# A change to a kernel

A Trainium2 kernel in Tile. Each change is traced through the code before it is run; then its result is given, and at the end why.

## The inputs

From the reference program:

~~~python
D_MODEL = 2048
BATCH = 1
SEQ = 256
DEPTH = 1
CHUNK = 64
D_MIX = D_MODEL
D_CONV = D_MIX // 2
D_SSM = D_MIX - D_CONV
CONV_WIDTH = 31
SSM_GROUP = 16
SSM_GROUPS = D_SSM // SSM_GROUP
SSM_STATE = 64
N_MEM = 256
MEM_HEADS = 4
MEM_HEAD_DIM = D_MODEL // MEM_HEADS
PEER_HEADS = 8
PEER_KEYS = 128
PEER_EXPERTS = PEER_KEYS * PEER_KEYS
PEER_DKEY = 128
PEER_HALF = PEER_DKEY // 2
PEER_TOPK = 16
PEER_BLOCK = 128
EPS = 1e-6
kernel_name = "hybrid_conv_s5_peer_memxattn"
F32 = jnp.float32
~~~

The reference program's inputs, by name, type and shape:

~~~text
x: float32 [1, 256, 2048]
mem: float32 [1, 256, 2048]
norm_mix_g: float32 [1, 2048]
w_in: float32 [1, 2048, 3072]
conv_w: float32 [1, 31, 1024]
conv_b: float32 [1, 1024]
conv_ln_g: float32 [1, 1024]
conv_ln_b: float32 [1, 1024]
ssm_lam_re: float32 [1, 64, 64]
ssm_lam_im: float32 [1, 64, 64]
ssm_log_dt: float32 [1, 64]
ssm_b_re: float32 [1, 64, 64, 16]
ssm_b_im: float32 [1, 64, 64, 16]
ssm_c_re: float32 [1, 64, 16, 64]
ssm_c_im: float32 [1, 64, 16, 64]
ssm_d: float32 [1, 1024]
ssm_glu_w: float32 [1, 1024, 1024]
grp_norm_conv_g: float32 [1, 1024]
grp_norm_ssm_g: float32 [1, 1024]
w_out: float32 [1, 2048, 2048]
norm_mem_g: float32 [1, 2048]
mem_norm_g: float32 [1, 2048]
w_q_mem: float32 [1, 2048, 2048]
w_kv_mem: float32 [1, 2048, 4096]
w_o_mem: float32 [1, 2048, 2048]
norm_ffn_g: float32 [1, 2048]
peer_w_q: float32 [1, 2048, 1024]
peer_keys: float32 [1, 8, 2, 128, 64]
peer_u: float32 [1, 16384, 2048]
peer_v: float32 [1, 16384, 2048]
final_norm_g: float32 [2048]
~~~

## The kernel

This version passes the check below. Parts that the changes do not touch are left out, as marked.

~~~python
import math
from contextlib import ExitStack
import concourse.bass as bass
import concourse.tile as tile
from concourse import mybir
from concourse.masks import make_identity
from concourse._compat import with_exitstack
F32 = mybir.dt.float32
F32R = mybir.dt.float32r
BF16 = mybir.dt.bfloat16
I32 = mybir.dt.int32
U32 = mybir.dt.uint32
AF = mybir.ActivationFunctionType
ALU = mybir.AluOpType
AX = mybir.AxisListType
PSUM = bass.MemoryType.PSUM
DRAM = bass.MemoryType.DRAM
P = 128
T = 256
NTT = T // P
D = 2048
KT = D // P
CH = 1024
CQ = CH // P
CW = 31
PAD = CW - 1
KG = 2
AHEAD = 500
S5_AHEAD = 700
NPAIR = 32
NS = 64
NH = 4
HD = D // NH
PH = 8
TOPK = 16
NSLOT = PH * TOPK
NB = 128
EPS = 1e-6
MAGIC = 12582912.0
TWO_PI_HI = 6.28125
TWO_PI_LO = 2.0 * math.pi - 6.28125
NEG = -3.0e38
GATHER_BUFS = 5
KD = 6
DU = KD * P
DG = D - DU
GROUPS = ((1, 1, 2, 2, 2), (2, 2, 2, 2))
GC = 576
GU = 64
DC = D - GC
COLS = [slice(c, min(c + 512, DC)) for c in range(0, DC, 512)]
NCH = len(COLS)
VG_BUFS = 6
VR_BUFS = 4
LRB = 4
NWHOLE = 1
POOL_M = 0
W_IN, W_K, W_V = True, True, True
TAIL_AT = 110
ROUTE_RATE = 2.9
DENSE_RATE = 1.0
BUILD_RATE = 2.9
R_X = "APAV"
R_BY = ("PAAA", "PAVPAPVA")
@with_exitstack
def trunk(ctx, tc, a, out, dbg=None):
    nc = tc.nc
    V, S, G, PE, SY = nc.vector, nc.scalar, nc.gpsimd, nc.tensor, nc.sync
    def bc(ap, shape):
        return ap.to_broadcast(shape)
    consts = ctx.enter_context(tc.tile_pool(name="consts", bufs=1))
    small = ctx.enter_context(tc.tile_pool(name="small", bufs=4))
    dram = ctx.enter_context(tc.tile_pool(name="dram", bufs=1, space=DRAM))
    ident = consts.tile([P, P], F32, name="ident")
    make_identity(nc, ident)
    ones = consts.tile([P, P], F32, name="ones")
    V.memset(ones, 1.0 / CH)
    eps_t = consts.tile([P, 1], F32, name="eps_t")
    V.memset(eps_t, EPS)
    iota = consts.tile([P, T], F32, name="iota")
    G.iota(iota.bitcast(I32), pattern=[[1, T]], base=0, channel_multiplier=0)
    V.tensor_copy(iota, iota.bitcast(I32))
    identb = consts.tile([P, P], BF16, name="identb")
    V.tensor_copy(identb, ident)
    negp = consts.tile([P, 1], F32, name="negp")
    G.iota(negp.bitcast(I32), pattern=[[0, 1]], base=0, channel_multiplier=-1)
    V.tensor_copy(negp, negp.bitcast(I32))
    h_dram = dram.tile([T, D], F32, name="h_dram")
    def split(hi, lo, src):
        S.copy(hi, src)
        V.tensor_sub(lo, src, hi.bitcast(F32))
    def row_bcast(vec):
        return bass.AP(tensor=vec.tensor, offset=vec.offset, ap=[[0, P], [1, D]])
    def rstd_of(dst, ssq, n):
        S.activation(dst, ssq, AF.Sqrt, bias=eps_t[: dst.shape[0]], scale=1.0 / n)
        V.reciprocal(dst, dst)
    def row_rstd(ssq, name):
        r = consts.tile([P, NTT], F32, name=name)
        V.tensor_reduce(r, ssq, axis=AX.X, op=ALU.add)
        rstd_of(r, r, D)
        return r
    wbx = ctx.enter_context(ExitStack())
    uctx = ctx.enter_context(ExitStack())
    with ExitStack() as wctx:
        atx = wctx.enter_context(ExitStack())
        wp = wctx.enter_context(tc.tile_pool(name="wp", bufs=3, side="right"))
        at = atx.enter_context(tc.tile_pool(name="at", bufs=1))
        psm = wctx.enter_context(tc.tile_pool(name="psm", bufs=3, space=PSUM))
        pst = wctx.enter_context(tc.tile_pool(name="pst", bufs=2, space=PSUM))
        def act_tiles(pool=None):
            pool = pool or at
            hi = [pool.tile([P, 4, T], F32R, name=f"aT_hi{j}") for j in range(KT // 4)]
            lo = [pool.tile([P, 4, T], F32R, name=f"aT_lo{j}") for j in range(KT // 4)]
            return hi, lo
        def whole_matmuls(ps, x, raw, j, begin, end, rows_out):
            for i in range(KG):
                k = (j - (KT // KG - NWHOLE)) * KG + i
                first, last = begin and i == 0, end and i == KG - 1
                if rows_out:
                    for tt in range(NTT):
                        PE.matmul(ps[tt], x[:, k, tt * P:(tt + 1) * P], raw[:, i, :], start=first, stop=last)
                else:
                    for cb in range(4):
                        PE.matmul(ps[cb // 2][:, cb % 2, :], raw[:, i, cb * P:(cb + 1) * P], x[:, k, :],
                                  start=first and cb % 2 == 0, stop=last and cb % 2 == 1, skip_group_check=True)
        def linear(x, w, c0, ncol, evac, rows_out, kt=KT, korder=None, pool_lo=False, ahead=AHEAD, whole=None):
            xh, xl = x
            js = korder or range(kt // KG)
            for n, c in enumerate(range(c0, c0 + ncol, 512)):
                ps = [psm.tile([P, 512] if rows_out else [P, 2, T], F32, name="mm", tag="mm") for _ in range(2)]
                for m, j in enumerate(js):
                    with tc.high_priority(offset=ahead):
                        raw = wp.tile([P, KG, 512], F32, name="w_raw", bufs=5)
                        SY.dma_start(raw, w[j * KG * P:(j + 1) * KG * P, c:c + 512].rearrange("(k p) c -> p k c", p=P))
                        full = whole is not None and j >= kt // KG - NWHOLE
                        if full:
                            whole_matmuls(ps, whole, raw, j, m == 0, m == len(js) - 1, rows_out)
                            continue
                        hi = wp.tile([P, KG, 512], F32R, name="w_hi")
                        lo = wp.tile([P, KG, 512], F32R, name="w_lo")
                        S.copy(hi, raw)
                        if pool_lo and m % 2 == POOL_M:
                            G.tensor_sub(raw, raw, hi.bitcast(F32))
                            S.copy(lo, raw)
                        else:
                            V.tensor_sub(lo, raw, hi.bitcast(F32))
                    for i in range(KG):
                        k = j * KG + i
                        first, last = m == 0 and i == 0, m == len(js) - 1 and i == KG - 1
                        ah, al = xh[k // 4][:, k % 4, :], xl[k // 4][:, k % 4, :]
                        if rows_out:
                            for tt in range(NTT):
                                o = ps[tt]
                                ts = slice(tt * P, (tt + 1) * P)
                                PE.matmul(o, ah[:, ts], hi[:, i, :], start=first, stop=False)
                                PE.matmul(o, ah[:, ts], lo[:, i, :], start=False, stop=False)
                                PE.matmul(o, al[:, ts], hi[:, i, :], start=False, stop=last)
                        else:
                            for cb in range(4):
                                o = ps[cb // 2][:, cb % 2, :]
                                wh = hi[:, i, cb * P:(cb + 1) * P]
                                wl = lo[:, i, cb * P:(cb + 1) * P]
                                PE.matmul(o, wh, ah, start=first and cb % 2 == 0, stop=False, skip_group_check=True)
                                PE.matmul(o, wh, al, start=False, stop=False, skip_group_check=True)
                                PE.matmul(o, wl, ah, start=False, stop=last and cb % 2 == 1, skip_group_check=True)
                for half in range(2):
                    evac(n, half, ps[half])
                yield n
        def run(g):
            for _ in g:
                pass
        h1_dram = dram.tile([P, NTT, D], F32, name="h1_dram")
        k_dram = dram.tile([P, KT, T], F32, name="k_dram")
        v_dram = dram.tile([P, NTT, D], F32, name="v_dram")
        with ExitStack() as mctx:
            rows = mctx.enter_context(tc.tile_pool(name="rows", bufs=1))
            mp = mctx.enter_context(tc.tile_pool(name="mp", bufs=1))
            s5w = mctx.enter_context(tc.tile_pool(name="s5w", bufs=2))
            psb = mctx.enter_context(tc.tile_pool(name="psb", bufs=1, space=PSUM))
            def load_norm(src, gain, name):
                ssq = consts.tile([P, NTT, 4], F32, name=f"ssq_{name}")
                x = act_tiles()
                xw = mp.tile([P, NWHOLE * KG, T], F32, name="x_whole")
                for n in range(4):
                    cs_ = slice(512 * n, 512 * n + 512)
                    xc = rows.tile([P, NTT, 512], F32, name="xc", bufs=2)
                    SY.dma_start(xc, src[:, cs_].rearrange("(t p) d -> p t d", p=P))
                    gb = rows.tile([P, 512], F32, name="gb", bufs=2)
                    SY.dma_start(gb, row_bcast(gain)[:, cs_])
                    for tt in range(NTT):
                        junk = rows.tile([P, 512], F32, name="sqj")
                        S.activation(junk, xc[:, tt, :], AF.Square, accum_out=ssq[:, tt, n:n + 1])
                    V.tensor_mul(xc, xc, bc(gb[:, None, :], [P, NTT, 512]))
                    for tt in range(NTT):
                        pt = pst.tile([P, 4, P], F32, name="pt", tag="pt")
                        for i in range(4):
                            PE.transpose(pt[:, i, :], xc[:, tt, i * P:(i + 1) * P], ident)
                        ts = slice(tt * P, (tt + 1) * P)
                        split(x[0][n][:, :, ts], x[1][n][:, :, ts], pt)
                        k0 = max(KT - NWHOLE * KG - 4 * n, 0)
# ... lines 201 to 203 left out
                r8 = small.tile([P, NTT], F32, name="r8")
                V.tensor_scalar(r8, r, float(CH), None, op0=ALU.mult)
                dg = mp.tile([P, NTT, P], F32, name="dg", bufs=1)
                pr = pst.tile([P, T], F32, name="pr", tag="pt")
                for tt in range(NTT):
                    V.tensor_scalar(dg[:, tt, :], ident, r8[:, tt:tt + 1], None, op0=ALU.mult)
                    PE.matmul(pr[:, tt * P:(tt + 1) * P], ones, dg[:, tt, :], start=tt == 0, stop=tt == 1,
                              skip_group_check=True)
                rb = mp.tile([P, T], F32, name="rstd_bc")
                V.tensor_copy(rb, pr)
                return x, xw, r, rb
            def scaled(dst, ps, rb):
                S.copy(dst, ps)
                G.tensor_mul(dst, dst, bc(rb[:, None, :], [P, 2, T]))
            xT, xW, _, rbx = load_norm(a["x"], a["norm_mix_g"], "x")
            uT = mp.tile([P, CQ, T], F32, name="uT")
            run(linear(xT, a["w_in"], 2 * CH, CH, lambda n, half, ps: V.tensor_mul(
                uT[:, 4 * n + 2 * half:4 * n + 2 * half + 2, :], ps, bc(rbx[:, None, :], [P, 2, T])), False, ahead=0))
            lamr = rows.tile([NPAIR, P], F32, name="lamr", tag="gb", bufs=2)
            SY.dma_start(lamr, a["ssm_lam_re"].rearrange("(j w) p -> j (w p)", w=2))
            lami = rows.tile([NPAIR, P], F32, name="lami", tag="gb", bufs=2)
            SY.dma_start(lami, a["ssm_lam_im"].rearrange("(j w) p -> j (w p)", w=2))
            ldt = mp.tile([NPAIR, 2], F32, name="ldt")
            SY.dma_start(ldt, a["ssm_log_dt"].rearrange("(j w) -> j w", w=2))
            dtt = mp.tile([NPAIR, 2], F32, name="dtt")
            S.activation(dtt, ldt, AF.Exp)
            pack = mp.tile([NPAIR, 4, P], F32, name="pack")
            dtb = bc(dtt[:, :, None], [NPAIR, 2, NS])
            V.tensor_copy(pack[:, 0, :], lamr)
            V.tensor_copy(pack[:, 1, :], lami)
# ... lines 234 to 237 left out
            ptp = pst.tile([P, 4, P], F32, name="pt", tag="pt")
            for i in range(4):
                PE.transpose(ptp[:, i, :NPAIR], pack[:, i, :], ident[:NPAIR, :NPAIR])
            lam = mp.tile([P, 4, NPAIR], F32, name="lam")
            V.tensor_copy(lam, ptp[:, :, :NPAIR])
            lr, li, er, ei = (lam[:, i, :] for i in range(4))
            sc = mp.tile([P, 16, NPAIR], F32, name="sc")
            def s(i):
                return sc[:, i, :]
            rad = mp.tile([P, NPAIR], F32, name="rad")
# ... lines 248 to 254 left out
            fh = mp.tile([P, NPAIR], F32R, name="fh")
            S.copy(fh, s(2))
            fl = mp.tile([P, NPAIR], F32, name="fl")
            V.tensor_sub(fl, s(2), fh.bitcast(F32))
            S.activation(s(3), s(2), AF.Sin, scale=6.283185)
            S.activation(s(4), s(2), AF.Sin, scale=math.pi)
            V.tensor_mul(s(5), s(4), s(4))
            V.tensor_scalar(s(5), s(5), -2.0, 1.0, op0=ALU.mult, op1=ALU.add)
# ... lines 263 to 278 left out
            BT = [mp.tile([P, 2, CQ, P], F32R, name=f"BT{i}") for i in range(2)]
            CT = mp.tile([P, 2, CQ, P], F32, name="CT")
            for half in range(2):
                js = slice(half * 16, half * 16 + 16)
                braw = rows.tile([P, 2, 16, 16], F32, name="braw", tag="xc", bufs=2)
                for i, nm in enumerate(("ssm_b_re", "ssm_b_im")):
                    SY.dma_start(braw[:, i], a[nm].rearrange("(j w) p h -> (w p) j h", w=2)[:, js, :])
                bbd = rows.tile([P, 2, 16, 2, 16], F32, name="bbd", tag="xc", bufs=2)
                V.memset(bbd, 0.0)
                tb = rows.tile([P, 2, 16, 16], F32, name="tb", tag="sqj")
                for i, (u, v, op) in enumerate(((cr, ci, ALU.subtract), (ci, cr, ALU.add))):
                    V.tensor_mul(tb[:, 0], braw[:, 0], bc(u[:, js, None], [P, 16, 16]))
                    V.tensor_mul(tb[:, 1], braw[:, 1], bc(v[:, js, None], [P, 16, 16]))
                    for w in range(2):
                        ws = slice(w * NS, (w + 1) * NS)
                        V.tensor_tensor(bbd[ws, i, :, w, :], tb[ws, 0], tb[ws, 1], op=op)
                for i in range(2):
                    pt = pst.tile([P, 4, P], F32, name="pt", tag="pt")
# ... lines 297 to 300 left out
            par_i = mp.tile([P, 1], I32, name="par_i")
            G.iota(par_i, pattern=[[0, 1]], base=0, channel_multiplier=1)
            V.tensor_scalar(par_i, par_i, 4, 1, op0=ALU.logical_shift_right, op1=ALU.bitwise_and)
            par = mp.tile([P, 2], F32, name="par")
            V.tensor_copy(par[:, 1:2], par_i)
            V.tensor_scalar(par[:, 0:1], par[:, 1:2], -1.0, 1.0, op0=ALU.mult, op1=ALU.add)
            for i, nm in enumerate(("ssm_c_re", "ssm_c_im")):
                craw = rows.tile([P, CQ, NS], F32, name="craw", tag="xc", bufs=2)
                SY.dma_start(craw, a[nm].rearrange("(q g) h p -> (g h) q p", q=CQ))
                cbd = rows.tile([P, CQ, 2, NS], F32, name="cbd", tag="xc", bufs=2)
# ... lines 311 to 313 left out
                for hh in range(2):
                    pt = pst.tile([P, 4, P], F32, name="pt", tag="pt")
                    for q in range(4):
                        PE.transpose(pt[:, q, :], cbd[:, hh * 4 + q].rearrange("p w s -> p (w s)"), ident)
                    S.copy(CT[:, i, hh * 4:hh * 4 + 4, :], pt)
            vecs = mp.tile([6 * CQ, P], F32, name="vecs")
            for i, nm in enumerate(("conv_b", "conv_ln_g", "conv_ln_b", "grp_norm_conv_g", "grp_norm_ssm_g",
                                    "ssm_d")):
                SY.dma_start(vecs[i * CQ:(i + 1) * CQ, :], a[nm].rearrange("(q p) -> q p", p=P))
            cw = rows.tile([CW, CH], F32, name="cw", tag="xc", bufs=2)
            SY.dma_start(cw, a["conv_w"])
            pt = pst.tile([P, 4, P], F32, name="pt", tag="pt")
            PE.transpose(pt[:, 0, :6 * CQ], vecs, ident[:6 * CQ, :6 * CQ])
            colv = mp.tile([P, 6, CQ], F32, name="colv")
            V.tensor_copy(colv.rearrange("p a q -> p (a q)"), pt[:, 0, :6 * CQ])
            cwT = mp.tile([P, CQ, CW], F32, name="cwT")
            for hh in range(2):
                pt = pst.tile([P, 4, P], F32, name="pt", tag="pt")
                for q in range(4):
                    qq = hh * 4 + q
                    PE.transpose(pt[:, q, :CW], cw[:, qq * P:(qq + 1) * P], ident[:CW, :CW])
                V.tensor_copy(cwT[:, hh * 4:hh * 4 + 4, :], pt[:, :, :CW])
            iot_c = mp.tile([P, T], F32, name="iot_c")
            V.tensor_scalar(iot_c, iota, -float(P), None, op0=ALU.add)
            cpad = mp.tile([P, CQ, PAD + T], F32, name="cpad")
            V.memset(cpad[:, :, :PAD], 0.0)
            def ev_a(n):
                return lambda _, half, ps: scaled(cpad[:, 4 * n + 2 * half:4 * n + 2 * half + 2, PAD:], ps, rbx)
            def ev_g(n):
                def f(_, half, ps):
                    sg = s5w.tile([P, 2, T], F32, name="sg", tag="sg")
                    scaled(sg, ps, rbx)
                    S.activation(sg, sg, AF.Sigmoid)
                    o = cpad[:, 4 * n + 2 * half:4 * n + 2 * half + 2, PAD:]
                    V.tensor_mul(o, o, sg)
                return f
            def s5_tables(q):
                shp = [P, 4, T]
                v = sn = s5w.tile(shp, F32, name="sn")
                w = s5w.tile(shp, F32, name="ph_w", bufs=1)
                n = cs = s5w.tile(shp, F32, name="cs")
                for i in range(4):
                    S.activation(v[:, i, :], iot_c, AF.Copy, scale=fh.bitcast(F32)[:, 4 * q + i:4 * q + i + 1])
                    S.activation(w[:, i, :], iot_c, AF.Copy, scale=fl[:, 4 * q + i:4 * q + i + 1])
                G.tensor_add(n, v, w)
                G.tensor_scalar(n, n, 1.0, MAGIC, op0=ALU.mult, op1=ALU.add)
# ... lines 360 to 362 left out
                V.tensor_scalar(v, v, 0.5, -0.5, op0=ALU.min, op1=ALU.max)
                S.activation(cs, v, AF.Sin, scale=math.pi)
                S.activation(sn, v, AF.Sin, scale=6.283185)
                S.activation(cs, cs, AF.Square, scale=math.sqrt(2.0))
                S.activation(cs, cs, AF.Copy, scale=-1.0, bias=1.0)
                return sn, cs
            def s5_body(q, tables):
                sn, cs = tables
                shp = [P, 4, T]
                zr = s5w.tile(shp, F32, name="zr", tag="s5a")
                zi = s5w.tile(shp, F32, name="zi", tag="s5b")
                t1 = s5w.tile(shp, F32, name="t1", tag="s5c", bufs=1)
                t2 = s5w.tile(shp, F32, name="t2", tag="s5d", bufs=1)
                uh, ul = (s5w.tile([P, T], F32R, name=nm, bufs=1) for nm in ("uh", "ul"))
                split(uh, ul, uT[:, q, :])
                for hh in range(2):
                    hs = slice(2 * hh, 2 * hh + 2)
                    bu = psb.tile([P, 2, 2, T], F32, name="bu")
                    for i in range(2):
                        for jj in range(2):
                            jl = 2 * hh + jj
                            ps = slice(32 * jl, 32 * jl + 32)
                            for b, x, st, sp in ((0, uh, True, False), (0, ul, False, False), (1, uh, False, True)):
                                PE.matmul(bu[:, jj, i, :], BT[b][ps, i, q, :], x[ps, :], start=st, stop=sp)
                    V.tensor_mul(zr[:, hs], bu[:, :, 0], cs[:, hs])
# ... lines 388 to 397 left out
                t3 = s5w.tile(shp, F32, name="t3", tag="s5c", bufs=1)
                t4 = s5w.tile(shp, F32, name="t4", tag="s5d", bufs=1)
# ... lines 400 to 403 left out
                yp = psb.tile([P, T], F32, name="yp")
# ... lines 405 to 411 left out
            def s5_next():
                q = s5["q"]
                if q < CQ:
                  with tc.high_priority(offset=S5_AHEAD):
                    now = s5["tables"]
                    s5["tables"] = s5_tables(q + 1) if q + 1 < CQ else None
                    s5_body(q, now)
                    s5["q"] = q + 1
# ... lines 420 to 425 left out
            def ev_k(n, half, ps):
                t = s5w.tile([P, 2, T], F32, name="kv_ev", tag="sg")
                scaled(t, ps, rbm)
                SY.dma_start(k_dram[:, 4 * n + 2 * half:4 * n + 2 * half + 2, :], t)
            def ev_v(n, tt, ps):
                t = s5w.tile([P, 512], F32, name="kv_ev", tag="sg")
                S.activation(t, ps, AF.Copy, scale=rstd_e[:, tt:tt + 1])
                SY.dma_start(v_dram[:, tt, 512 * n:512 * n + 512], t)
            for _ in linear(memT, a["w_kv_mem"], 0, D, ev_k, False, pool_lo=True, whole=memW if W_K else None):
                s5_next()
            kv_v = linear(memT, a["w_kv_mem"], D, D, ev_v, True, pool_lo=True, whole=memW if W_V else None)
            run(kv_v)
            for j in range(2):
                z = uT[:, 4 * j:4 * j + 4, :]
                S.activation(z, z, AF.Gelu_apprx_tanh)
            def chan_sum(parts):
                ps = pst.tile([P, T], F32, name="chs", tag="pt")
                for q in range(CQ):
                    PE.matmul(ps, ones, parts[q // 4][:, q % 4, :], start=q == 0, stop=q == CQ - 1)
                return ps
            def squares(src):
                out = []
                for j in range(2):
                    t = s5w.tile([P, 4, T], F32, name="sqh", tag="s5b")
                    S.activation(t, src[:, 4 * j:4 * j + 4, :], AF.Square)
                    out.append(t)
                return out
            def chan_rstd(ps):
                r = mp.tile([P, T], F32, name="ch_r", bufs=2)
                S.activation(r, ps, AF.Sqrt, bias=eps_t, scale=1.0)
                V.reciprocal(r, r)
                return r
            def group_norm(src, col, hi, lo):
                r = chan_rstd(chan_sum(squares(src)))
                for j in range(2):
                    for q in range(4 * j, 4 * j + 4):
                        V.scalar_tensor_tensor(src[:, q, :], src[:, q, :], colv[:, col, q:q + 1], r, op0=ALU.mult,
                                               op1=ALU.mult)
                    split(hi[j], lo[j], src[:, 4 * j:4 * j + 4, :])
            zs = ([s5w.tile([P, 4, T], F32R, name="zh", tag="sn") for _ in range(2)],
                  [s5w.tile([P, 4, T], F32R, name="zl", tag="cs") for _ in range(2)])
            for j in range(2):
                split(zs[0][j], zs[1][j], uT[:, 4 * j:4 * j + 4, :])
            def ev_glu(n, half, ps):
                sg = s5w.tile([P, 2, T], F32, name="sg", tag="sg")
                S.activation(sg, ps, AF.Sigmoid)
                o = uT[:, 4 * n + 2 * half:4 * n + 2 * half + 2, :]
                V.tensor_mul(o, o, sg)
# ... lines 474 to 476 left out
            def ev_half(n, tt, ps):
                t = rows.tile([P, 512], F32, name="xh", tag="xc", bufs=2)
                cs_ = slice(512 * n, 512 * n + 512)
                SY.dma_start(t, a["x"][tt * P:(tt + 1) * P, cs_])
                V.tensor_add(t, t, ps)
                SY.dma_start(h1_dram[:, tt, cs_], t)
            run(linear(yT, a["w_out"], 0, D, ev_half, True, korder=list(range(4, 8))))
            acc = mp.tile([P, CQ, T], F32, name="acc")
            for k in range(CW):
# ... lines 486 to 497 left out
            for q in range(CQ):
                S.activation(acc[:, q, :], acc[:, q, :], AF.Silu, bias=colv[:, 2, q:q + 1],
                             scale=colv[:, 1, q:q + 1])
            group_norm(acc, 3, yT[0][:2], yT[1][:2])
        at2 = wctx.enter_context(tc.tile_pool(name="at2", bufs=1, side="right", reuse_waits="tile"))
        psa = wctx.enter_context(tc.tile_pool(name="psa", bufs=2, space=PSUM))
        with ExitStack() as actx:
            ap_ = actx.enter_context(tc.tile_pool(name="ap", bufs=1, reuse_waits="tile"))
            h = ap_.tile([P, NTT, D], F32, name="h")
            for n in range(4):
                SY.dma_start(h[:, :, 512 * n:512 * n + 512], h1_dram[:, :, 512 * n:512 * n + 512])
            def gained(x, gain, ssq, spill=None):
                gbs = {}
                def ev(n, tt, ps):
                    cs_ = slice(512 * n, 512 * n + 512)
                    if tt == 0:
                        gbs[n] = ap_.tile([P, 512], F32, name="gb", bufs=2)
# ... lines 515 to 517 left out
                    hg = ap_.tile([P, 512], F32, name="hg", bufs=3)
# ... lines 519 to 524 left out
                    junk = ap_.tile([P, 512], F32, name="sqj")
                    S.activation(junk, o, AF.Square, accum_out=ssq[:, tt, n:n + 1])
                    pt = pst.tile([P, 4, P], F32, name="pt", tag="pt")
                    for i in range(4):
                        PE.transpose(pt[:, i, :], hg[:, i * P:(i + 1) * P], ident)
                    ts = slice(tt * P, (tt + 1) * P)
                    split(x[0][n][:, :, ts], x[1][n][:, :, ts], pt)
                return ev
            ssq_m = consts.tile([P, NTT, 4], F32, name="ssq_m")
            hT = act_tiles(at2)
            ev_h = gained(hT, a["norm_mem_g"], ssq_m)
            run(linear(yT, a["w_out"], 0, D, ev_h, True, korder=list(range(4))))
            rstd_m = row_rstd(ssq_m, "rstd_m")
            isc = 1.0 / math.sqrt(HD)
            V.tensor_scalar(rstd_m, rstd_m, isc, None, op0=ALU.mult)
            oT = act_tiles()
            qTs = {}
            terms = ((0, 0), (0, 1), (1, 0))
            def hi_lo(shape, name):
                return [ap_.tile(shape, F32R, name=f"{name}{i}", bufs=1) for i in range(2)]
            def ev_q(hd, half, ps):
                if half == 0:
                    kT = hi_lo([P, 4, T], "kT")
                    vN = hi_lo([P, NTT, HD], "vN")
                    for x, src in ((kT, k_dram[:, 4 * hd:4 * hd + 4, :]), (vN, v_dram[:, :, hd * HD:(hd + 1) * HD])):
                        raw = ap_.tile(list(src.shape), F32, name="kv_raw", bufs=2)
                        SY.dma_start(raw, src)
                        split(*x, raw)
                    qTs[hd] = hi_lo([P, 4, T], "qT"), kT, vN
                qT, kT, vN = qTs[hd]
                split(qT[0][:, 2 * half:2 * half + 2, :], qT[1][:, 2 * half:2 * half + 2, :], ps)
                if half == 0:
                    return
                pT = hi_lo([P, NTT, T], "pT")
                for lt in range(NTT):
                    ls = slice(lt * P, (lt + 1) * P)
                    ss = psa.tile([P, T], F32, name="ss")
                    for k in range(4):
                        for x, y in terms:
                            PE.matmul(ss, qT[x][:, k, ls], kT[y][:, k, :], start=k == 0 and x + y == 0,
                                      stop=k == 3 and x == 1)
                    st = small.tile([P, 4], F32, name="sm_st")
                    V.reduce_max(st[:, 0:1], ss, axis=AX.X)
                    V.tensor_scalar(st[:, 1:2], st[:, 0:1], rstd_m[:, lt:lt + 1], -1.0, op0=ALU.mult, op1=ALU.mult)
                    e = ap_.tile([P, T], F32, name="e", bufs=2)
                    S.activation(e, ss, AF.Exp, bias=st[:, 1:2], scale=rstd_m[:, lt:lt + 1], accum_out=st[:, 2:3])
                    V.reciprocal(st[:, 3:4], st[:, 2:3])
                    V.tensor_scalar(e, e, st[:, 3:4], None, op0=ALU.mult)
                    pt = pst.tile([P, NTT, P], F32, name="ppt", tag="pt")
                    for mt in range(NTT):
                        PE.transpose(pt[:, mt, :], e[:, mt * P:(mt + 1) * P], ident)
                    split(pT[0][:, :, ls], pT[1][:, :, ls], pt)
                for d2 in range(2):
                    po = psa.tile([P, 2, T], F32, name="po", tag="ss")
                    for di in range(2):
                        d0 = (2 * d2 + di) * P
                        for mt in range(NTT):
                            for x, y in terms:
                                PE.matmul(po[:, di, :], vN[x][:, mt, d0:d0 + P], pT[y][:, mt, :],
                                          start=mt == 0 and di == 0 and x + y == 0,
                                          stop=mt == NTT - 1 and di == 1 and x == 1, skip_group_check=True)
                    split(oT[0][hd][:, 2 * d2:2 * d2 + 2, :], oT[1][hd][:, 2 * d2:2 * d2 + 2, :], po)
            kraw = ap_.tile([P, PH, 2, NS], F32, name="kraw")
            for hh in range(PH):
                SY.dma_start(kraw[:, hh], a["peer_keys"][hh].rearrange("s n k -> n s k"))
            kbd = at2.tile([P, PH, 2, P], F32, name="kbd")
            V.memset(kbd, 0.0)
            for g in range(2):
                pt = pst.tile([P, 4, P], F32, name="pt", tag="pt")
                for i in range(4):
                    PE.transpose(pt[:, i, :], kraw[:, 4 * g + i].rearrange("n s k -> n (s k)"), ident)
                V.tensor_copy(kbd[:NS, 4 * g:4 * g + 4, 0, :], pt[:NS])
                V.tensor_copy(kbd[NS:, 4 * g:4 * g + 4, 1, :], pt[NS:])
            run(linear(hT, a["w_q_mem"], 0, D, ev_q, False))
            ssq_f = consts.tile([P, NTT, 4], F32, name="ssq_f")
            fT = act_tiles(at2)
            hg_dram = dram.tile([P, NTT, D], F32, name="hg_dram")
            run(linear(oT, a["w_o_mem"], 0, D, gained(fT, a["norm_ffn_g"], ssq_f, hg_dram), True))
            rstd_f = row_rstd(ssq_f, "rstd_f")
        atx.close()
        ffn = wctx.enter_context(tc.tile_pool(name="ffn", bufs=1, side="right"))
        wb_p = wbx.enter_context(tc.tile_pool(name="wb_p", bufs=1))
        WB = wb_p.tile([P, NB, P], F32, name="WB")
        spare = [NB * P]
        def host(n):
            spare[0] -= n
            return WB.rearrange("p b t -> p (b t)")[:, spare[0]:spare[0] + n]
        rt = uctx.enter_context(tc.tile_pool(name="rt", bufs=1))
        up = uctx.enter_context(tc.tile_pool(name="up", bufs=1))
        gp = uctx.enter_context(tc.tile_pool(name="gp", bufs=GATHER_BUFS))
        hnF = up.tile([P, NTT, DG], F32, name="hnF")
        hnT = up.tile([P, KD, T], F32, name="hnT")
        eqs = [host(2 * TOPK * TOPK) for _ in range(2)]
        cands = host(2 * TOPK * TOPK)
        top_r = [host(n * PH * TOPK) for n in (2, 2, 2, 1, 2, 2)]
        sco = [host(PH * 2 * P).rearrange("p (h s n) -> p h s n", h=PH, s=2) for _ in range(NTT)][::-1]
        free_blocks = spare[0] // P
        def ev_pq(n, half, ps):
            qp = ffn.tile([P, 2, T], F32, name="qp", bufs=2)
            S.copy(qp, ps)
            hh = 4 * n + 2 * half
            for tt in range(NTT):
                ss = psa.tile([P, 2, 2 * P], F32, name="ss")
                for i in range(2):
                    PE.matmul(ss[:, i, :], qp[:, i, tt * P:(tt + 1) * P], kbd[:, hh + i].rearrange("p s n -> p (s n)"),
                              start=i == 0, stop=i == 1, skip_group_check=True)
                S.activation(sco[tt][:, hh:hh + 2].rearrange("p h s n -> p h (s n)"), ss, AF.Copy,
                             scale=rstd_f[:, tt:tt + 1])
        run(linear(fT, a["peer_w_q"], 0, PH * P, ev_pq, False))
        r8 = small.tile([P, NTT], F32, name="r8")
        V.tensor_scalar(r8, rstd_f, float(CH), None, op0=ALU.mult)
        dg = ffn.tile([P, NTT, P], F32, name="dg")
        pr = pst.tile([P, T], F32, name="pr", tag="pt")
        for tt in range(NTT):
            V.tensor_scalar(dg[:, tt, :], ident, r8[:, tt:tt + 1], None, op0=ALU.mult)
            PE.matmul(pr[:, tt * P:(tt + 1) * P], ones, dg[:, tt, :], start=tt == 0, stop=tt == 1,
                      skip_group_check=True)
        rbf = ffn.tile([P, T], F32, name="rbf")
        S.copy(rbf, pr)
        for n in range((KD + 3) // 4):
            w = min(KD - 4 * n, 4)
            o = hnT[:, 4 * n:4 * n + w, :]
            G.tensor_add(o, fT[0][n].bitcast(F32)[:, :w, :], fT[1][n].bitcast(F32)[:, :w, :])
            G.tensor_mul(o, o, bc(rbf[:, None, :], [P, w, T]))
        for tt in range(NTT):
            part = hnF[:, tt, :]
            SY.dma_start(part, hg_dram[:, tt, DU:])
            S.activation(part, part, AF.Copy, scale=rstd_f[:, tt:tt + 1])
    class Route:
        def __init__(self, tt):
            self.tt = tt
            self.mx, self.ix, self.ixf = (x.rearrange("p (h s k) -> p h s k", h=PH, s=2) for x in top_r[:3])
            self.pos = top_r[3].rearrange("p (h k) -> p h k", h=PH).bitcast(U32)
            self.ab, self.abf = (x.rearrange("p (s h k) -> p s h k", s=2, h=PH) for x in top_r[4:])
            self.ix, self.ab = self.ix.bitcast(U32), self.ab.bitcast(U32)
            self.tm = rt.tile([P, PH, TOPK], F32, name="tm", bufs=2)
            self.II = rt.tile([P, 2, PH, TOPK], F32, name="II", bufs=2)
            self.idx = rt.tile([P, PH, TOPK], I32, name="idx", bufs=2)
            self.uidx = rt.tile([P, PH, TOPK], I32, name="uidx", bufs=2)
            self.act = rt.tile([P, NSLOT], F32, name="act", bufs=2)
        def top16(self, vals, m16, i16):
            V.max(m16[:, 0:8], vals)
            yield
            V.max_index(i16[:, 0:8], m16[:, 0:8], vals)
            yield
            V.match_replace(vals, m16[:, 0:8], vals, NEG)
            yield
            V.max(m16[:, 8:16], vals)
            yield
            V.max_index(i16[:, 8:16], m16[:, 8:16], vals)
            yield
        def heads(self, g):
            start = sum(GROUPS[self.tt][:g])
            return start, GROUPS[self.tt][g]
        def group(self, g):
            h0, GH = self.heads(g)
            hs = slice(h0, h0 + GH)
            mx, ix, ixf, ab, abf, II, pos = self.mx, self.ix, self.ixf, self.ab, self.abf, self.II, self.pos
            for hh in range(h0, h0 + GH):
                for sd in range(2):
                    yield from self.top16(sco[self.tt][:, hh, sd, :], mx[:, hh, sd, :], ix[:, hh, sd, :])
            V.tensor_copy(ixf[:, hs], ix[:, hs])
            cand = cands[:, :GH * TOPK * TOPK].rearrange("p (h c) -> p h c", h=GH)
            for i in range(GH):
                hh = h0 + i
                shp = [P, TOPK, TOPK]
                V.tensor_tensor(cand[:, i, :].rearrange("p (x y) -> p x y", x=TOPK),
                                bc(mx[:, hh, 0, :, None], shp), bc(mx[:, hh, 1, None, :], shp), op=ALU.add)
                yield
                yield from self.top16(cand[:, i, :], self.tm[:, hh, :], pos[:, hh, :])
            V.tensor_scalar(ab[:, 0, hs], pos[:, hs], 4, None, op0=ALU.logical_shift_right)
            V.tensor_scalar(ab[:, 1, hs], pos[:, hs], 15, None, op0=ALU.bitwise_and)
            V.tensor_copy(abf[:, :, hs], ab[:, :, hs])
            for sd in range(2):
                eq = eqs[sd][:, :GH * TOPK * TOPK].rearrange("p (h k x) -> p h k x", h=GH, k=TOPK)
                shp = [P, GH * TOPK, TOPK]
                V.tensor_tensor(eq.rearrange("p h k x -> p (h k) x"),
                                bc(abf[:, sd, hs].rearrange("p h k -> p (h k)")[:, :, None], shp),
                                bc(iota[:, None, :TOPK], shp), op=ALU.is_equal)
                yield
                G.tensor_mul(eq, eq, bc(ixf[:, hs, sd, None, :], [P, GH, TOPK, TOPK]))
                yield
                V.tensor_reduce(II[:, sd, hs], eq, axis=AX.X, op=ALU.add)
                yield
            V.scalar_tensor_tensor(self.idx[:, hs], II[:, 0, hs], float(P), II[:, 1, hs], op0=ALU.mult, op1=ALU.add)
            V.tensor_scalar(self.uidx[:, hs], self.idx[:, hs], float(D // GU), float(DU // GU), op0=ALU.mult,
                            op1=ALU.add)
        def gates(self):
            gate = rt.tile([P, PH, TOPK], F32, name="gate")
            gs = rt.tile([P, 2, PH], F32, name="gs")
            V.tensor_sub(gate, self.tm, bc(self.tm[:, :, 0:1], [P, PH, TOPK]))
            S.activation(gate, gate, AF.Exp)
            yield
            V.tensor_reduce(gs[:, 0], gate, axis=AX.X, op=ALU.add)
            V.reciprocal(gs[:, 1], gs[:, 0])
            V.tensor_mul(gate, gate, bc(gs[:, 1, :, None], [P, PH, TOPK]))
            V.tensor_scalar(vidx[self.tt], self.idx.rearrange("p h k -> p (h k)"), float(D // GU), float(DC // GU),
                            op0=ALU.mult, op1=ALU.add)
            self.i2b = rt.tile([P, NSLOT], BF16, name="i2b", bufs=2)
            S.copy(self.i2b, self.II[:, 1].rearrange("p h k -> p (h k)"))
            yield
            pt = psu.tile([P, 3, P], F32, name="ptc", tag="pw")
# ... lines 727 to 729 left out
            self.tr = lr_p.tile([P, 3, P], F32, name="tr", bufs=2)
            S.copy(self.tr, pt)
            self.cT = lr_p.tile([P, P], F32, name="cT", bufs=2)
            self.dn = lr_p.tile([P, P], F32, name="dn", bufs=2)
            yield
        def act_rows(self):
            pt = psu.tile([P, P], F32, name="ptc", tag="pw")
            PE.transpose(pt, self.act, ident)
            self.aT = lr_p.tile([P, P], F32, name="aT", bufs=2)
            S.copy(self.aT, pt)
        def weigh(self, ts):
            dn = self.dn[:, ts]
            V.tensor_add(dn, dn, self.aT[:, ts])
            S.activation(dn, dn, AF.Gelu_apprx_tanh)
            V.tensor_mul(self.cT[:, ts], dn, self.tr[:, 0, ts])
        def coefs(self):
            pt = psu.tile([P, P], F32, name="ptc", tag="pw")
            PE.transpose(pt, self.cT, ident)
            S.copy(coef[self.tt], pt)
        def dots(self, g, each):
            table = a["peer_u"].rearrange("e (q c) -> (e q) c", c=GU)
            h0, GH = self.heads(g)
            for hh in range(h0, h0 + GH):
                for k in range(TOPK):
                    u = gp.tile([P, DG], F32, name="u")
                    G.indirect_dma_start(out=u, out_offset=None, in_=table,
                                         in_offset=bass.IndirectOffsetOnAxis(ap=self.uidx[:, hh, k:k + 1], axis=0))
                    j = hh * TOPK + k
                    V.scalar_tensor_tensor(u, u, 1.0, hnF[:, self.tt, :], op0=ALU.mult, op1=ALU.mult,
                                           accum_out=self.act[:, j:j + 1])
                    each()
    coef = [consts.tile([P, NSLOT], F32, name=f"coef{tt}") for tt in range(NTT)]
    vidx = [consts.tile([P, NSLOT], I32, name=f"vidx{tt}") for tt in range(NTT)]
    wa_p = ctx.enter_context(tc.tile_pool(name="wa_p", bufs=1, side="right", reuse_waits="tile"))
    lr_x = ctx.enter_context(ExitStack())
    lr_p = lr_x.enter_context(tc.tile_pool(name="lr_p", bufs=LRB, side="right", reuse_waits="tile"))
    psx = ctx.enter_context(ExitStack())
    psu = psx.enter_context(tc.tile_pool(name="psu", bufs=2, space=PSUM))
    W = [wa_p.tile([P, NB, P], F32, name="WA"), WB]
    def dense():
        for b in range(NB):
            if b == free_blocks - free_blocks % 2:
                run(routing)
            raw = lr_p.tile([P, DU], F32, name="raw", bufs=4)
            SY.dma_start(raw, a["peer_u"][b * P:(b + 1) * P, :DU])
            pt = psu.tile([P, KD, P], F32, name="ut")
            for k in range(KD):
                PE.transpose(pt[:, k, :], raw[:, k * P:(k + 1) * P], ident)
            ut = lr_p.tile([P, KD, P], F32, name="ut", bufs=2)
            S.copy(ut, pt)
            if b % 2 == 0:
                ps = psu.tile([P, 2, T], F32, name="sy")
            for k in range(KD):
                PE.matmul(ps[:, b % 2, :], ut[:, k, :], hnT[:, k, :], start=k == 0 and b % 2 == 0,
                          stop=k == KD - 1 and b % 2 == 1, skip_group_check=True)
            if b % 2:
                for tt in range(NTT):
                    S.copy(W[tt][:, b - 1:b + 1, :], ps[:, :, tt * P:(tt + 1) * P])
            yield
    def one_hot(R, i1T, t, by):
        if by == "P":
            G.tensor_scalar(R, iota[:, :P], i1T[:, t:t + 1], 1.0, op0=ALU.is_equal, op1=ALU.mult)
        elif by == "A":
            S.activation(R, iota[:, :P], AF.Abs, bias=i1T[:, t:t + 1], scale=-1.0)
            S.activation(R, R, AF.Relu, bias=1.0, scale=-1.0)
        else:
            V.tensor_scalar(R, iota[:, :P], i1T[:, t:t + 1], None, op0=ALU.is_equal)
    def extract(route, g):
        R = lr_p.tile([P, 4, P], F32, name="R", tag="raw", bufs=4)
        pb = psu.tile([P, 4, P], F32, name="pb", tag="ut")
        for i in range(4):
            PE.matmul(pb[:, i, :], bc(identb[:, 4 * g + i:4 * g + i + 1], [P, P]), route.i2b, start=i == 0, stop=i == 3,
                      skip_group_check=True)
            one_hot(R[:, i, :], route.tr[:, 1], 4 * g + i, R_X[i])
        yield
        E = lr_p.tile([P, 4, P], F32, name="E", tag="ut", bufs=2)
        S.activation(E, pb, AF.Abs, bias=negp[:, 0:1], scale=1.0)
        S.activation(E, E, AF.Relu, bias=1.0, scale=-1.0)
        yield
        y = psu.tile([P, 4, P], F32, name="y", tag="sy")
        for i in range(4):
            PE.matmul(y[:, i, :], E[:, i, :], W[route.tt][:, :, 4 * g + i], start=i == 0, stop=i == 3,
                      skip_group_check=True)
        yield
        for i in range(4):
            junk = lr_p.tile([P, P], BF16, name="junk", bufs=1)
# ... lines 816 to 819 left out
    def build(route, g, R=None, by=None):
        i1T, i2T = route.tr[:, 1], route.tr[:, 2]
        if by:
            R = lr_p.tile([P, 4, P], F32, name="R", tag="raw", bufs=4)
        pw = psu.tile([P, 4, P], F32, name="pw")
        for i in range(4):
            t = 4 * g + i
            L = lr_p.tile([P, P], F32, name="L")
            if by:
                one_hot(R[:, i, :], i1T, t, by[t % len(by)])
            V.tensor_scalar(L, iota[:, :P], i2T[:, t:t + 1], route.cT[:, t:t + 1], op0=ALU.is_equal, op1=ALU.mult)
            PE.matmul(pw[:, i, :], L, R[:, i, :], start=i == 0, stop=i == 3, skip_group_check=True)
            if i % 2:
                yield
# ... lines 834 to 836 left out
    def route_all():
        for tt in range(NTT):
            if tt:
                routes[tt] = Route(tt)
            for g in range(len(GROUPS[tt])):
                yield from routes[tt].group(g)
                ready.add((tt, g))
    class Pace:
        def __init__(self, gen, rate):
            self.gen, self.rate, self.due = gen, rate, 0.0
        def __call__(self):
            self.due += self.rate
            while self.due >= 1.0:
                self.due -= 1.0
                next(self.gen, None)
    def settle():
# ... lines 853 to 857 left out
        for g in range(P // 4):
            R = yield from extract(r, g)
            r.weigh(slice(4 * g, 4 * g + 4))
            if last:
                yield from build(r, *last)
# ... lines 863 to 875 left out
    def each_a():
        for p in paces:
            p()
# ... lines 879 to 890 left out
    routes[1].act_rows()
    routes[1].weigh(slice(0, P))
    for g in range(P // 4):
        run(build(routes[1], g, by=R_BY[1]))
    routes[1].coefs()
    uctx.close()
    vraw_p = ctx.enter_context(tc.tile_pool(name="vraw_p", bufs=VR_BUFS, reuse_waits="tile"))
    psx.close()
    lr_x.close()
    pacc_a = ctx.enter_context(tc.tile_pool(name="pacc_a", bufs=1, space=PSUM, reuse_waits="tile"))
    vs = ctx.enter_context(tc.tile_pool(name="vs", bufs=2, reuse_waits="tile"))
    vg = ctx.enter_context(tc.tile_pool(name="vg", bufs=VG_BUFS, reuse_waits="tile"))
    pacc_b = ctx.enter_context(tc.tile_pool(name="pacc_b", bufs=1, space=PSUM, reuse_waits="tile"))
    acc = [p.tile([P, NCH, 512], F32, name="acc") for p in (pacc_a, pacc_b)]
    accg = [vs.tile([P, GC], F32, name=f"accg{tt}", bufs=1) for tt in range(NTT)]
    for tt in range(NTT):
        SY.dma_start(accg[tt], h_dram[tt * P:(tt + 1) * P, DC:])
    def gathered():
        table = a["peer_v"].rearrange("e (q c) -> (e q) c", c=GU)
        for tt in range(NTT):
            for j in range(NSLOT):
                v = vg.tile([P, GC], F32, name="v")
                G.indirect_dma_start(out=v, out_offset=None, in_=table,
                                     in_offset=bass.IndirectOffsetOnAxis(ap=vidx[tt][:, j:j + 1], axis=0))
                V.scalar_tensor_tensor(accg[tt], v, coef[tt][:, j:j + 1], accg[tt], op0=ALU.mult, op1=ALU.add)
                yield
    def used(tt, i):
        b = 8 + i * (D // P)
        return W[tt][:, b:b + D // P, :].rearrange("p b t -> p (b t)")
    h3, sq = ([used(tt, i) for tt in range(NTT)] for i in range(2))
    gF = used(0, 2)
    def load_tail():
        SY.dma_start(gF, row_bcast(a["final_norm_g"]))
        for tt in range(NTT):
            SY.dma_start(h3[tt][:, :DC], h_dram[tt * P:(tt + 1) * P, :DC])
    gathering = gathered()
    done = 0
    for b in range(NB):
        if b == TAIL_AT:
            load_tail()
        wh = vs.tile([P, NTT, P], F32R, name="wh")
        wl = vs.tile([P, NTT, P], F32R, name="wl")
        for tt in range(NTT):
            split(wh[:, tt, :], wl[:, tt, :], W[tt][:, b, :])
        vr = vraw_p.tile([P, DC], F32, name="vr")
        SY.dma_start(vr, a["peer_v"][b * P:(b + 1) * P, :DC])
        vh = vs.tile([P, DC], F32R, name="vh")
        vl = vs.tile([P, DC], F32R, name="vl")
        split(vh, vl, vr)
        for tt in range(NTT):
# ... lines 941 to 948 left out
    for tt in range(NTT):
        st = small.tile([P, NCH + 3], F32, name="rms_st")
# ... lines 951 to 958 left out
        rstd_of(st[:, NCH + 2:NCH + 3], st[:, NCH + 1:NCH + 2], D)
        for c, cs_ in enumerate([slice(DC, D)] + COLS):
            if c % 2:
                S.activation(sq[tt][:, cs_], h3[tt][:, cs_], AF.Copy, scale=st[:, NCH + 2:NCH + 3])
            else:
                V.tensor_scalar(sq[tt][:, cs_], h3[tt][:, cs_], st[:, NCH + 2:NCH + 3], None, op0=ALU.mult)
            SY.dma_start(out[tt * P:(tt + 1) * P, cs_], sq[tt][:, cs_])
_SHAPES = {
    "x": (T, D), "mem": (T, D), "norm_mix_g": (D,), "w_in": (D, 3 * CH), "conv_w": (CW, CH), "conv_b": (CH,),
    "conv_ln_g": (CH,), "conv_ln_b": (CH,), "ssm_lam_re": (64, NS), "ssm_lam_im": (64, NS), "ssm_log_dt": (64,),
    "ssm_b_re": (64, NS, 16), "ssm_b_im": (64, NS, 16), "ssm_c_re": (64, 16, NS), "ssm_c_im": (64, 16, NS),
    "ssm_d": (CH,), "ssm_glu_w": (CH, CH), "grp_norm_conv_g": (CH,), "grp_norm_ssm_g": (CH,), "w_out": (D, D),
    "norm_mem_g": (D,), "mem_norm_g": (D,), "w_q_mem": (D, D), "w_kv_mem": (D, 2 * D), "w_o_mem": (D, D),
    "norm_ffn_g": (D,), "peer_w_q": (D, PH * P), "peer_keys": (PH, 2, P, NS), "peer_u": (P * P, D),
    "peer_v": (P * P, D), "final_norm_g": (D,),
}
def kernel(**inputs):
# ... lines 976 to 980 left out
    for name, shape in _SHAPES.items():
        arr = np.ascontiguousarray(inputs[name]).reshape(shape)
        arrays[f"in_{name}"] = arr
        aps[name] = nc.dram_tensor(f"in_{name}", shape, F32, kind="ExternalInput").ap()
    out = nc.dram_tensor("out_0", (T, D), F32, kind="ExternalOutput").ap()
    with tile.TileContext(nc, schedule_with_timeline_sim=True) as tc:
        trunk(tc, aps, out)
    r = run_bass_kernel_spmd(nc, [arrays], core_ids=[0])
    return r.results[0]["out_0"].reshape(1, T, D)
~~~

## The check

Each version is built for the chip and then run in the instruction-level simulator with its race detector on. The run must end, and the outputs must be finite and agree with the reference within bounds. A version can fail by a data race, a semaphore race, a deadlock, NaN or inf, wrong values, a read of memory that it has not written, or a refusal by the build. The simulator fills memory that was never written with NaN and refuses most reads of bytes that still belong to an earlier tile. Tile gives a tile its slot at its first write; tiles of one tag take their slots in the order in which the code first writes them, while other ready work may be reordered; a deadlock over slots is found when the kernel is built. The race detector takes semaphore waits and drains, with what follows from them, as order. Queue order serves between TensorE's matmuls and transposes, except in the row-tile case below; on another engine it does not order a compute instruction's write after an earlier compute instruction's read, whatever the distance. It also counts as data races, when nothing orders them, two engines on one PSUM bank and 32-partition quadrant, reads included; two matmuls from different row tiles of one tiling mode into one bank and quadrant; and two Pool instructions in which different Q7 cores both read or both write the same 16 partitions, the cores being counted from each operand's start partition. A wait on an engine's compute instruction covers its earlier compute instructions. Most reads of SBUF or PSUM bytes last written under another tensor's name are refused, padding included.

## Change 1, to the kernel above

~~~diff
--- before.py
+++ after.py
@@ -41,7 +41,7 @@
 TWO_PI_LO = 2.0 * math.pi - 6.28125
 NEG = -3.0e38
 GATHER_BUFS = 5
-KD = 6
+KD = 5
 DU = KD * P
 DG = D - DU
 GROUPS = ((1, 1, 2, 2, 2), (2, 2, 2, 2))
@@ -587,14 +587,12 @@
             kraw = ap_.tile([P, PH, 2, NS], F32, name="kraw")
             for hh in range(PH):
                 SY.dma_start(kraw[:, hh], a["peer_keys"][hh].rearrange("s n k -> n s k"))
-            kbd = at2.tile([P, PH, 2, P], F32, name="kbd")
-            V.memset(kbd, 0.0)
+            kT8 = at2.tile([P, PH, P], F32, name="kT8")
             for g in range(2):
                 pt = pst.tile([P, 4, P], F32, name="pt", tag="pt")
                 for i in range(4):
                     PE.transpose(pt[:, i, :], kraw[:, 4 * g + i].rearrange("n s k -> n (s k)"), ident)
-                V.tensor_copy(kbd[:NS, 4 * g:4 * g + 4, 0, :], pt[:NS])
-                V.tensor_copy(kbd[NS:, 4 * g:4 * g + 4, 1, :], pt[NS:])
+                V.tensor_copy(kT8[:, 4 * g:4 * g + 4, :], pt)
             run(linear(hT, a["w_q_mem"], 0, D, ev_q, False))
             ssq_f = consts.tile([P, NTT, 4], F32, name="ssq_f")
             fT = act_tiles(at2)
@@ -623,23 +621,25 @@
             qp = ffn.tile([P, 2, T], F32, name="qp", bufs=2)
             S.copy(qp, ps)
             hh = 4 * n + 2 * half
-            for tt in range(NTT):
-                ss = psa.tile([P, 2, 2 * P], F32, name="ss")
-                for i in range(2):
-                    PE.matmul(ss[:, i, :], qp[:, i, tt * P:(tt + 1) * P], kbd[:, hh + i].rearrange("p s n -> p (s n)"),
-                              start=i == 0, stop=i == 1, skip_group_check=True)
-                S.activation(sco[tt][:, hh:hh + 2].rearrange("p h s n -> p h (s n)"), ss, AF.Copy,
-                             scale=rstd_f[:, tt:tt + 1])
+            for sd in range(2):
+                ss = psa.tile([P, NTT, 2, P], F32, name="ss")
+                ks = slice(sd * NS, sd * NS + NS)
+                for tt in range(NTT):
+                    for i in range(2):
+                        PE.matmul(ss[:, tt, i, :], qp[ks, i, tt * P:(tt + 1) * P], kT8[ks, hh + i, :],
+                                  start=tt + i == 0, stop=tt + i == 2, skip_group_check=True)
+                for tt in range(NTT):
+                    S.activation(sco[tt][:, hh:hh + 2, sd, :], ss[:, tt], AF.Copy, scale=rstd_f[:, tt:tt + 1])
         run(linear(fT, a["peer_w_q"], 0, PH * P, ev_pq, False))
         r8 = small.tile([P, NTT], F32, name="r8")
         V.tensor_scalar(r8, rstd_f, float(CH), None, op0=ALU.mult)
-        dg = ffn.tile([P, NTT, P], F32, name="dg")
+        dg = ffn.tile([P, NTT, P], F32, name="dg", tag="rbf")
         pr = pst.tile([P, T], F32, name="pr", tag="pt")
         for tt in range(NTT):
             V.tensor_scalar(dg[:, tt, :], ident, r8[:, tt:tt + 1], None, op0=ALU.mult)
             PE.matmul(pr[:, tt * P:(tt + 1) * P], ones, dg[:, tt, :], start=tt == 0, stop=tt == 1,
                       skip_group_check=True)
-        rbf = ffn.tile([P, T], F32, name="rbf")
+        rbf = ffn.tile([P, T], F32, name="rbf", tag="qp", bufs=2)
         S.copy(rbf, pr)
         for n in range((KD + 3) // 4):
             w = min(KD - 4 * n, 4)
~~~

### Trace

1. The hunks, in order.
- `KD` 6 → 5: `DU` 768 → 640, `DG` 1280 → 1408. Touches `hnT`, `hnF`, `u`, `raw`, the PSUM tile "ut" in `psu`, the SBUF `ut`, and `uidx`.
- `kbd` [P,8,2,128] and its memset go. `kT8` [P,8,128] in `at2` is filled by one `V.tensor_copy` per `g` from `pt`.
- `ev_pq`: the outer loop runs over `sd`. `ss` becomes [P,2,2,128] in `psa`, tag "ss". Matmuls have K=64 on partitions `ks`. The activation writes `sco[tt][:, hh:hh+2, sd, :]`.
- `dg` gets tag "rbf" in `ffn` (bufs=1).
- `rbf` gets tag "qp" with bufs=2.

2. `KD=5`, indices. `uidx = idx*32 + DU//GU`, and 640/64 = 10 exactly. The gather starts at column 640 of the expert row and reads 1408 elements, ending at 2048, the row end. For the last expert the start row is 16383·32+10 = 524266, exact in fp32, and 22 rows of 64 end at 524288, the table size. `hnF` loads `hg_dram[:, tt, DU:]`, 1408 wide, matching `u`. The dense part covers columns 0..639, so the two parts still tile D.

3. `hnT` loop. `(5+3)//4 = 2` trips: n=0 has w=4 (k 0..3), n=1 has w=1 (k 4). `fT[0][1][:, :1, :]` is feature block 4. All five planes read by `hnT[:, k, :]` in `dense` are written.

4. PSUM in `psu`. The "ut" tile falls from 3072 B to 2560 B, two banks either way. `pt[:, k, :]` for k=0..3 fills the first bank and k=4 starts the second at byte 2048, so no transpose crosses a bank. Tags: ut 2×2, sy 1×2, pw 1×2, total 8 banks. The score group has `start=k == 0 and b % 2 == 0` and `stop=k == KD - 1 and b % 2 == 1`, and the stop follows `KD`. The tag "ut" in `lr_p` also holds `E` (2048 B), under the 2560 B slot. The tag "raw" holds `R` (2048 B), under 2560 B.

5. SBUF change from `KD`, per partition. `hnF` grows 2·128·4 = 1024 B, `hnT` shrinks 1024 B, and `u` grows 512 B × 5 = 2560 B. `raw` shrinks 512 × 4 = 2048 B and `ut` 512 × 2 = 1024 B. In the `dense` phase the net is −512 B. In the phase where `rt`, `up` and `gp` open beside `wp`, `at2` and `ffn`, the growth is +2560 B. Against it `at2` loses 4096 B (`kbd` 8192 → `kT8` 4096). `ffn` goes from qp 4096 + dg 1024 + rbf 1024 to qp 4096 + tag "rbf" 1024, saving 1024 B. The net is −2560 B. Both phases shrink.

6. `kT8` contents. `kraw[:, h]` is n × (s k), and its transpose has partition (s·64+k) and column n. So `kT8[0:64, h, :]` holds side 0 keys and `kT8[64:128, h, :]` side 1. The copy covers all 128 partitions and four heads per `g`, and g=0,1 cover 0..7, so nothing needs the removed memset. The memset carried only a write-before-write edge on `kbd`. The copy is a VectorE read of PSUM with an fp32 SBUF write, which is legal. Tile orders it after the four transposes.

7. Matmul arithmetic. `qp[:, i, :]` holds head `hh+i`, with 128 query features on partitions. The old product against the block-diagonal `kbd` gave side s from partitions s·64..s·64+63, plus zeros. The new one contracts `qp[ks, i, tokens]` with `kT8[ks, hh+i, :]`. Both start at partition 0 (sd=0) or 64 (sd=1), so the operands agree on the row position, as the Trainium skill, "TensorE: Matmul & The Clock Gate", requires. The output is [128 tokens, 128 keys] from partition 0. The first trip has hh=0, a middle one (n=1, half=0) hh=4, and the last hh=6, reading heads 6 and 7.

8. Flags. `ss` is 2·2·128·4 = 2048 B, one bank, the same size as before and as `po`. The order of (tt,i) is (0,0) start, (0,1), (1,0), (1,1) stop. `tt + i == 0` holds only first and `tt + i == 2` only last. The Trainium skill, "PSUM — Partial Sum Buffer", states that the first flag clears written-bits over the whole bank on the quadrants written, here all four. The other three matmuls write disjoint columns 128, 256 and 384 with clear bits, so they overwrite.

9. Do two row tiles write one bank without order? The sd=0 matmuls use rows 0..63 and the sd=1 matmuls rows 64..127. `ss = psa.tile(...)` stands inside `for sd`, so each row tile has its own tile, and within one tile all four matmuls share `ks`. With bufs=2 the eight allocations (4 calls × 2) normally alternate between two banks. Two live tiles do not share a bank. If a slot passes from one sd to the other, the new tile's first write waits for the release of the old one. That release depends on both `S.activation` reads, and the tt=1 read waited on matmul (1,1), which covers the earlier matmuls. The order is then a semaphore chain through ScalarE, not queue order. The full-row matmuls of `linear` write `psm` banks, not these.

10. Engines on the `ss` bank. The activation for tt=0 reads columns 0..255 while matmuls for tt=1 write 256..511 of the same bank. All four matmuls are traced before the activations, and Tile serializes same-bank pairs of two engines within a tile, so the read follows the writes. Only ScalarE reads `ss`.

11. `sco` writes. `sco[tt][:, hh:hh+2, sd, :]` is [P,2,128] with step 256, and `ss[:, tt]` is [P,2,128] indexed by i. Over hh = 0,2,4,6, both sd and both tt, every element is written once before `top16` reads it. The scale `rstd_f[:, tt]` matches tokens on partitions.

12. Tags in `ffn`. `dg` is alone on tag "rbf", because `rbf` now names tag "qp". Tag "qp" sees qp#0..3, then `rbf` (1024 B in a 2048 B slot), with the same bufs=2. Can `rbf` deadlock? It is written after qp#3 and needs a freed slot. qp#2 is released after its eight matmuls, which need only `psa` slots freed by activations traced before `S.copy(rbf, pr)`. None of those depends on `rbf` or `pr`. `pr` holds one of two `pst` slots meanwhile, and `ev_pq` uses none. `S.copy(rbf, pr)` writes all [P,256] before `G.tensor_mul` reads it, so no old `qp` bytes are read. No later tile asks for tag "qp".

13. Lines of `extract`, `build`, `gained` and `settle` are partly left out, and any use of `DU` or `KD` there is not visible.

14. Weighing. No printed line yields a fault. Space falls, the gather offsets stay aligned, the flags give four clean overwrites, and the retagging has no cycle. The riskiest new access is the pair of K=64 matmul groups at rows 0 and 64 writing `psa`. It is closed by `ss = psa.tile([P, NTT, 2, P], F32, name="ss")` inside `for sd in range(2)`. The version is expected to pass.

Verdict before the run: it passes the check (chance of passing: 85 in 100).

### Result

The version passed the check.

## Why change 1 passed

A near version failed with a data race:

~~~text
PsumBankConflict: PSUM bank conflict (core 0): PE WRITE(ss_7970) and the earlier PE WRITE(ss_7970) both use PSUM bank 5, partitions 0-31, and nothing orders them: the earlier instruction is PE instruction #4813 and engine PE is only synchronized with PE instructions through #4803. PSUM collision: two Tensor Engine matmuls from different row tiles (stationary operands at SBUF partitions 0 and 64, tiling mode 64x128) write the same PSUM bank quadrant (partitions 0-127 and 0-127) without ordering. The PE array runs different row tiles of one tiling mode concurrently; on trn2 this is NRT error 1004 (PSUM_COLLISION) at 4 or more fp32 columns per matmul and silently wrong sums at 1-2 columns.
[cut]
~~~

From that version to this one:

~~~diff
--- before.py
+++ after.py
@@ -622,13 +622,13 @@
             S.copy(qp, ps)
             hh = 4 * n + 2 * half
-            for tt in range(NTT):
-                ss = psa.tile([P, 2, 2, P], F32, name="ss")
-                for i in range(2):
-                    for sd in range(2):
-                        ks = slice(sd * NS, sd * NS + NS)
-                        PE.matmul(ss[:, i, sd, :], qp[ks, i, tt * P:(tt + 1) * P], kT8[ks, hh + i, :],
-                                  start=i + sd == 0, stop=i + sd == 2, skip_group_check=True)
-                S.activation(sco[tt][:, hh:hh + 2], ss, AF.Copy,
-                             scale=rstd_f[:, tt:tt + 1])
+            for sd in range(2):
+                ss = psa.tile([P, NTT, 2, P], F32, name="ss")
+                ks = slice(sd * NS, sd * NS + NS)
+                for tt in range(NTT):
+                    for i in range(2):
+                        PE.matmul(ss[:, tt, i, :], qp[ks, i, tt * P:(tt + 1) * P], kT8[ks, hh + i, :],
+                                  start=tt + i == 0, stop=tt + i == 2, skip_group_check=True)
+                for tt in range(NTT):
+                    S.activation(sco[tt][:, hh:hh + 2, sd, :], ss[:, tt], AF.Copy, scale=rstd_f[:, tt:tt + 1])
         run(linear(fT, a["peer_w_q"], 0, PH * P, ev_pq, False))
         r8 = small.tile([P, NTT], F32, name="r8")
~~~

The risk was the K=64 score matmuls. `ks = slice(sd * NS, sd * NS + NS)` puts the operands at partition 0 or 64, two row tiles.

The rule, from the check and the message: matmuls from different row tiles of one tiling mode may not write one bank and quadrant on queue order alone. The Trainium skill, "PSUM — Partial Sum Buffer", agrees: error 1004 at 4 or more fp32 columns, wrong sums at 1-2. These matmuls write 128 columns.

The near version allocated `ss` per `tt` and ran `for sd in range(2)` innermost. `ss[:, i, 0, :]` and `ss[:, i, 1, :]` shared one 2048 B tile, one bank, on partitions 0-127. The message names `ss_7970` twice, bank 5, stationary partitions 0 and 64, and #4813 beyond the synchronized #4803. The pair is likely the first sd=0 and sd=1 matmuls. Disjoint columns gave no protection.

Here `ss = psa.tile([P, NTT, 2, P], F32, name="ss")` stands inside `for sd`, so all four matmuls of a tile share `ks`. Live tiles hold separate banks, and a reused slot waits for the `S.activation` reads, which waited on the matmuls. The original kernel was safe because the zero-padded `kbd` kept the contraction on all 128 partitions. This version on a chip: not run.

The trace in hindsight. Step 9 decided it: it asked whether two row tiles write one bank and closed on the allocation inside `for sd`, which is what the near version lacked. One remark in step 6 is too narrow: the memset did not carry "only a write-before-write edge", since it also wrote the zero blocks of `kbd` that the old full-height matmuls read. Its conclusion stands, because `kT8` has no such blocks. The counts hold on recount: 524266 + 22 = 524288, 2560 B for "ut", 8 banks in `psu`, nets of −512 B and −2560 B.

Step 13 rested on left-out lines. Step 5 gave differences without totals, and steps 9, 10 and 12 rested on Tile's slot release and same-bank ordering. The pass settles these for the build and simulator: space fits, tag "qp" does not deadlock, no race is reported, and the values agree with `KD = 5`.

To carry over. When a zero-padded full-height matmul is replaced by matmuls on partition slices of the operands, list the start partitions of all matmuls writing each PSUM tile. Check that each row tile has its own tile or bank, since disjoint columns and TensorE queue order do not separate them.
